# A change to a kernel

A Trainium2 kernel in raw Bass. Each change is traced through the code before it is run; then its result is given, and at the end why.

## The inputs

From the reference program:

~~~python
D_MODEL = 1024
BATCH = 1
SEQ = 512
DEPTH = 2
GRID_W = 64
CTX_LEN = 256
D_MIX = D_MODEL
D_FOURIER = D_MIX // 2
FOURIER_GROUPS = 8
FOURIER_GW = D_FOURIER // FOURIER_GROUPS
D_MLSTM = D_MIX - D_FOURIER
MLSTM_HEADS = 4
MLSTM_HD = D_MLSTM // MLSTM_HEADS
N_GATE = 4 * MLSTM_HEADS
D_IN = D_FOURIER + 2 * D_MLSTM + N_GATE
CONV_K = 3
CHUNK = 128
D_FF = 2816
N_MOD = 9
FFN_RES = 0.5
EPS = 1e-6
kernel_name = "hybrid_fourier_mlstm_macaron_dit"
_drawn_inputs = setup_inputs
def setup_inputs(seed: int = 0) -> dict:
    key = jax.random.key(seed)
    ks = jax.random.split(key, 20)
    nrm = lambda k, shape, s: jax.random.normal(k, shape, jnp.float32) * s
    forget_bias = jnp.linspace(3.0, 6.0, MLSTM_HEADS, dtype=jnp.float32)
    gb = nrm(ks[14], (DEPTH, 4, MLSTM_HEADS), 0.1)
    gb = gb + jnp.stack([jnp.zeros_like(forget_bias), forget_bias,
                         jnp.zeros_like(forget_bias), forget_bias])[None]
    return {
        "x": nrm(ks[0], (BATCH, SEQ, D_MODEL), 1.0),
        "c": nrm(ks[1], (BATCH, D_MODEL), 1.0),
        "ctx": nrm(ks[2], (BATCH, CTX_LEN, D_MODEL), 1.0),
        "c_ctx": nrm(ks[3], (D_MODEL,), 1.0),
        "w_ada": nrm(ks[4], (DEPTH, D_MODEL, N_MOD * D_MODEL), 0.5 * D_MODEL ** -0.5),
        "b_ada": nrm(ks[5], (DEPTH, N_MOD * D_MODEL), 0.02),
        "norm_w": 1.0 + nrm(ks[6], (DEPTH, 6, D_MODEL), 0.05),
        "w_ff_in": nrm(ks[7], (DEPTH, 2, D_MODEL, 2 * D_FF), D_MODEL ** -0.5),
        "w_ff_out": nrm(ks[8], (DEPTH, 2, D_FF, D_MODEL), D_FF ** -0.5),
        "w_in": nrm(ks[9], (DEPTH, D_MODEL, D_IN), D_MODEL ** -0.5),
        "w_fmix": nrm(ks[10], (DEPTH, FOURIER_GROUPS, FOURIER_GW, FOURIER_GW), FOURIER_GW ** -0.5),
        "conv_w": nrm(ks[11], (DEPTH, CONV_K, CONV_K, D_MLSTM), (CONV_K * CONV_K) ** -0.5),
        "conv_b": nrm(ks[12], (DEPTH, D_MLSTM), 0.02),
        "w_qkv": nrm(ks[13], (DEPTH, 3, MLSTM_HEADS, MLSTM_HD, MLSTM_HD), MLSTM_HD ** -0.5),
        "gate_b": gb,
        "mlstm_norm_w": 1.0 + nrm(ks[15], (DEPTH, D_MLSTM), 0.05),
        "w_out": nrm(ks[16], (DEPTH, D_MIX, D_MODEL), D_MIX ** -0.5),
    }
def setup_inputs(seed=0):
    import zlib
    import numpy as np
    out = dict(_drawn_inputs(seed))
    spreads = {}
    factors = {'conv_b': 3.072, 'mlstm_norm_w': 4.469}
    for name, (base, spread) in spreads.items():
        noise = np.random.default_rng([zlib.crc32(name.encode()), seed]).standard_normal(out[name].shape)
        drawn = base * np.exp(spread * noise) if base else spread * noise
        out[name] = __import__('jax').numpy.asarray(drawn.astype(out[name].dtype))
    for name, factor in factors.items():
        out[name] = (out[name] * factor).astype(out[name].dtype)
    return out
~~~

## The kernel

This version passes the check below. Parts that the changes do not touch are left out, as marked.

~~~python
from contextlib import ExitStack, contextmanager
import numpy as np
import concourse.bass as bass
from concourse import mybir
F32 = mybir.dt.float32
F32R = mybir.dt.float32r
BF16 = mybir.dt.bfloat16
ALU = mybir.AluOpType
ACT = mybir.ActivationFunctionType
AX_X = mybir.AxisListType.X
P = 128
D = 1024
KC = D // P
SEQ, CTX = 512, 256
TOK = SEQ + CTX
NT, NTL = TOK // P, SEQ // P
DEPTH = 2
D_FF = 2816
FC = D_FF // P
HEADS, HD = 4, 128
GW = 384
GT = GW // P
# ... lines 23 to 26 left out
START = 1
# ... lines 28 to 47 left out
ST = FC - LEAD
def plan():
    subs = []
    units = iter([(n, n // 4 + 4, n % 4) for n in range(4 * (DEPTH * HALVES - 4))])
    slot = hj = y = done = proj = mix = gate = fast = 0
    xn = NT
    for l in range(DEPTH):
        for j in range(3):
# ... lines 56 to 59 left out
            k_slots = 4 if kind == "mix" else FC // 2
# ... lines 61 to 112 left out
def tiles_of(sub):
    first = sub["groups"][0]
    return [list(range(first)), list(range(first, sum(sub["groups"])))]
def streams(half):
    return 1 if half >= (DEPTH - 1) * HALVES + 10 else 2
def build(nc, x_in, w_ada0, w_ada_t, c_row_in, norm_w, w_ff_in, w_ff_out, w_in, w_gates, w_out, w_qkv, cvec_in, gate_b_in,
          b_col_in, nw_col_in, convw_in, convb_in, hn_w_in, fmix_in, dft_l_in, dft_c_in, dft_g_in, tri_in, x_out, out):
    ctx = ExitStack()
    with ctx:
# ... lines 122 to 144 left out
        gate_row = sb("gate_row", [P, 2, D])
# ... lines 146 to 156 left out
        stat = sb("stat", [P, 6, 8])
# ... lines 158 to 162 left out
        ps = ctx.enter_context(nc.psum_tensor("ps", [P, 8, 512], F32))
# ... lines 164 to 212 left out
        def ys(i):
            return at(A_YS + i * D, D) if i < 3 else at(A_H + HG + KC * HB + (i - 3) * D, D)
# ... lines 215 to 276 left out
        S = {}
# ... lines 278 to 327 left out
        def psum_tile(i):
            return ps[:, 2 * i:2 * i + 2, :].rearrange("p b n -> p (b n)")
# ... lines 330 to 351 left out
        def mixer_act(act, sub, split_w, first_out):
# ... lines 353 to 356 left out
            def evac(ch):
                n = n0 + ch // 2 + (1 if ch >= 4 else 0)
                act.wait_ge(S["w_used"], 2 * n + ch % 2 + 1 + START)
# ... lines 360 to 463 left out
        def mixer_dve(dve, own, sub, split_w, first_out):
# ... lines 465 to 491 left out
            def gates_copy():
                dve.wait_ge(S["w_used"], 2 * (n0 + 3) + START)
# ... lines 494 to 523 left out
            def gates_m():
# ... lines 525 to 527 left out
                for d in range(2):
                    for h in range(HEADS):
                        sl = slice(d * 32 + h, d * 32 + h + 21, 4)
                        ins = nc.vector.tensor_tensor_scan(m0[:, sl], rmax0[:, sl], btot0[:, sl], 0.0, ALU.max, ALU.add)
# ... lines 532 to 535 left out
            def gates_rows():
# ... lines 537 to 540 left out
                nc.vector.tensor_scalar(d_row[0:64], m_row[0:64], -1.0, cols[0:64, 0:1], ALU.mult, ALU.add)
                nc.vector.tensor_scalar(nm_row[0:64], m_row[0:64], -1.0, None, ALU.mult)
                nc.vector.tensor_scalar(rw_row[0:64], r_row[0:64], cols[0:64, 1:2], None, ALU.subtract).then_inc(S["g_rows"], 1)
            def gates_arg():
                dve.wait_ge(S["g_T"], m + 1)
                nc.vector.scalar_tensor_tensor(out=em_arg, in0=ps[:, 7, 0:64], scalar=-1.0, in1=b_tok, op0=ALU.mult,
# ... lines 547 to 565 left out
            def values(h, d):
                if d == 0:
                    dve.wait_ge(S["qkv_sb"], 4 * (4 * m + h) + 4)
                nc.vector.tensor_tensor(wv[:, d], vtok, wst[:, d, :, h].unsqueeze(2).to_broadcast([P, NT, HV]), ALU.mult).then_inc(S["wv_sb"], 1)
            def states(h, d):
# ... lines 571 to 574 left out
                for k in range(NT - 1):
                    col = scan_col(d, k, h)
                    ins = nc.vector.scalar_tensor_tensor(out=cst[:, d, k + 1, :], in0=cst[:, d, k, :], scalar=dec[:, col:col + 1],
                                                         in1=ps[:, 4 + k // 3, (k % 3) * HV:(k % 3 + 1) * HV],
                                                         op0=ALU.mult, op1=ALU.add)
# ... lines 580 to 582 left out
            def scores(h, d):
# ... lines 584 to 586 left out
                for g in range(2):
                    nt = len(outs[g])
                    wg = wt[:, d, g * GT:g * GT + nt, :].rearrange("p t n -> p (t n)")
                    ins = nc.vector.tensor_tensor(wg, wg, ps[:, g, 0:nt * P], ALU.mult)
                ins.then_inc(S["p_sb"], 1)
            def gather(h, d):
                md = 2 * (4 * m + h) + d
                parts = [(g, len(outs[g]), num[:, d, g * GT:g * GT + len(outs[g]), :]) for g in range(2)]
                dve.wait_ge(S["inter_mm"], md + 1)
                for g, nt, ng in parts:
                    ins = nc.vector.tensor_tensor(ng, ps[:, inter_bank[d] + g, 0:nt * HV].rearrange("p (t n) -> p t n", n=HV),
                                                  wi[:, d, g * GT:g * GT + nt, h].unsqueeze(2).to_broadcast([P, nt, HV]), ALU.mult)
# ... lines 599 to 604 left out
                for g, nt, ng in parts:
                    ins = nc.vector.tensor_tensor(ng, ng, ps[:, intra_bank[d] + g, 0:nt * HV].rearrange("p (t n) -> p t n", n=HV), ALU.add)
# ... lines 607 to 609 left out
            def combine(h):
# ... lines 611 to 613 left out
                link(nc.vector.scalar_tensor_tensor(out=den[:, 1, :, 0:n_out], in0=dn, scalar=-1.0, in1=dn, op0=ALU.mult, op1=ALU.max))
# ... lines 615 to 618 left out
                own.mark(nc.vector.tensor_tensor(hs, num[:, 0, 0:n_out, 0:HD], rd[0], ALU.mult))
                link(nc.vector.tensor_tensor(back, back, rd[1], ALU.mult))
                link(nc.vector.tensor_tensor(hs, hs, back, ALU.add))
# ... lines 622 to 627 left out
            def normed(h):
                dve.wait_ge(S["hstd"], 4 * m + h + 1)
                link(nc.vector.reciprocal(den[:, 0, 1, 0:n_out], den[:, 0, 0, 0:n_out]))
                for t in range(n_out):
                    ins = nc.vector.tensor_scalar(hsum(h)[:, t, :], hsum(h)[:, t, :], mv[:, t, 0:1], den[:, 0, 1, t:t + 1], ALU.subtract, ALU.mult)
                ins.then_inc(S["hn"], 1)
            def mixed(h):
                dve.wait_ge(S["hnT"], 4 * m + h + 1)
                for g in range(2):
                    w = len(outs[g]) * P
                    mg = mixT[:, g, 4 + h, 0:w]
                    ins = nc.vector.scalar_tensor_tensor(out=mg, in0=ps[:, 6 + g, 0:w], scalar=hn_w[:, l, h:h + 1], in1=mg,
                                                         op0=ALU.mult, op1=ALU.mult)
                ins.then_inc(S["mix_done"], 1)
            dve.wait_ge(S["w_used"], 2 * (n0 + 7) + START)
# ... lines 643 to 663 left out
        def head_out(pe, sub, h):
# ... lines 665 to 667 left out
            for t in range(n_out):
                ins = nc.tensor.transpose(ps[:, 6 + t // GT, (t % GT) * P:(t % GT + 1) * P], hsum(h)[:, t, :], ident[:])
            ins.then_inc(S["hnT"], 1)
        def mixer_pe(pe, sub, turn_late, banks_free):
            mm = nc.tensor.matmul
            m, n0 = sub["mix"], sub["slot"]
            outs = tiles_of(sub)
            n_out = sum(sub["groups"])
            ctx_out = n_out == NT
            def chunk(ch, groups):
                n = n0 + ch // 2 + (1 if ch >= 4 else 0)
                pe.wait_ge(S["w_lo"], n + 1 + START)
# ... lines 680 to 684 left out
                for k in range(KC):
                    for i, (w, xx) in enumerate(((hi, xn_hi), (hi, xn_lo), (lo, xn_hi))):
# ... lines 687 to 690 left out
                if groups != [0] or ch >= 4:
                    ins.then_inc(S["w_used"], 1)
            pe.wait_ge(S["xn_done"], sub["xn"] - GT)
            for i in range(GT):
# ... lines 695 to 698 left out
            turn_late(sub, GT - 1)
# ... lines 700 to 705 left out
            pe.wait_ge(S["w_lo"], n + 1 + START)
            hi = w_hi[n % 2][:, 0:KC * 16].rearrange("p (k j) -> p k j", k=KC)
            lo = w_lo[n % 2][:, 0:KC * 16].rearrange("p (k j) -> p k j", k=KC)
            for k in range(KC):
                for i, (xx, w) in enumerate(((xn_hi, hi), (xn_lo, hi), (xn_hi, lo))):
# ... lines 711 to 713 left out
            ins.then_inc(S["w_used"], 2)
            chunk(4, out_groups)
            pe.wait_ge(S["g_cp"], m + 1)
            for t in range(NT):
                ins = nc.tensor.transpose(ps[:, 7, t * 16:t * 16 + 16], acc[0:16, t // GT, (t % GT) * P:(t % GT + 1) * P], ident[0:16, 0:16])
# ... lines 719 to 738 left out
            for i, row in enumerate((m_row, d_row, rw_row)):
# ... lines 740 to 743 left out
            def project(h, a):
# ... lines 745 to 749 left out
                for g in range(2):
                    if a < 2:
                        w = (len(outs[g]) if a == 0 else GT) * P
                        ins = mm(ps[:, b0 + g, 0:w], qkv_w[:, a, h, :], convT[:, h, g * GW:g * GW + w], start=True, stop=True)
                    else:
                        for t in range(g * GT, (g + 1) * GT):
                            src = (convT if a == 2 else xmT)[:, h, t * P:(t + 1) * P]
                            ins = mm(ps[:, b0 + g, (t % GT) * P:(t % GT + 1) * P], src, qkv_w[:, a - 1, h, :],
                                     start=True, stop=True)
                ins.then_inc(S["qkv_mm"], 1)
            def maxima(h, d):
# ... lines 761 to 767 left out
                for g in range(2):
                    nt = len(outs[g])
                    mm(ps[:, b0 + g, 0:nt * P], ident_bf[:], mask[:, d, :].unsqueeze(1).to_broadcast([P, nt, P]), start=True, stop=False)
                    for i, t in enumerate(outs[g]):
# ... lines 772 to 775 left out
            def likeness(h):
# ... lines 777 to 780 left out
                for t in outs[0] + outs[1]:
                    sl = slice(t * P, (t + 1) * P)
                    ins = mm(ps[:, t // GT, (t % GT) * P:(t % GT + 1) * P], kT[:, sl], qT[:, sl], start=True, stop=True)
# ... lines 784 to 795 left out
            def inter(h, d):
# ... lines 797 to 799 left out
                for t in outs[0] + outs[1]:
                    g, i = t // GT, t % GT
# ... lines 802 to 804 left out
            def intra(h, d):
# ... lines 806 to 809 left out
                for t in outs[0] + outs[1]:
                    g, i = t // GT, t % GT
# ... lines 812 to 819 left out
            def dft(h):
# ... lines 821 to 823 left out
                for t in range(NTL):
                    ins = mm(ps[:, 7, :], xab[:, t, :], dft_l[:, t, :], start=(t == 0), stop=(t == NTL - 1))
                if ctx_out:
                    for t in range(2):
                        ins = mm(ps[:, 6, 0:CTX], xab[:, NTL + t, :], dft_c[:, t, :], start=(t == 0), stop=(t == 1))
                ins.then_inc(S["f_mm"], 1)
            def transform(h):
                pe.wait_ge(S["ab_sb"], 4 * m + h + 1)
                pe.wait_ge(S["folded"], 4 * m + h + 1)
                def tile(t):
                    return mixT[:, t // GT, h, (t % GT) * P:(t % GT + 1) * P]
                for b, t0, nt in ((6, 0, NTL), (7, NTL, NT - NTL))[:2 if ctx_out else 1]:
# ... lines 836 to 867 left out
        def _(sp):
            loop = plain_loop(sp)
            def load(n, par, src, width=SLOT, split=None):
                if not isinstance(n, int) or n >= 2:
                    sp.wait_ge(S["w_lo"], n - 1 + START)
                dst = raw[par][:, 0:width] if split is None else raw[par][:].rearrange("p (c n) -> p c n", c=split)
                sp.dma_start(dst, src).then_inc(S[f"w_raw{par}"], 16)
            def unit(count, half, u):
                l, h = divmod(half, HALVES)
                sp.wait_ge(S["ada_used"], 2 * count + START)
# ... lines 878 to 887 left out
            for sub in SUBS:
                l, j, n0 = sub["l"], sub["j"], sub["slot"]
                par0 = n0 % 2
                if sub["kind"] == "ffn":
# ... lines 892 to 896 left out
                    for k in ahead:
                        if k + 1 in ahead:
                            load(n0 + k + 1, (par0 + k + 1) % 2, w_ff_in[l, j // 2, k + 1 - LEAD])
                        if k == LEAD and sub["fast"] and sub["st"]:
# ... lines 901 to 903 left out
                        if sub["fast"] and k >= 2 * LEAD:
# ... lines 905 to 916 left out
                for g in range(len(sub["groups"])):
                    pb = (n0 + sub["in_slots"] + g * sub["k_slots"]) % 2
                    held = None
                    for s, n, par, what, st in out_steps(sub, g, loop, 0):
                        load(n, (pb + par) % 2, w[s], split=2)
                        if sub["fast"] and g == 0 and isinstance(s, int) and s == 1:
                            sp.wait_ge(S["prod"], 6 * ST * (sub["st"] + 1) - 1)
                            if sub["st"]:
                                sp.wait_ge(S["xs_out"], 16 * NT * sub["st"])
                            for t in range(NT):
                                sp.dma_start(x[:, t, :], (x_out if sub["st"] else x_in)[t]).then_inc(S["x_back"], 16)
# ... lines 928 to 930 left out
            for p_ in range(NTL):
                sp.wait_ge(S["x_new"], SUBS[-1]["y"] + p_ + 1)
                sp.dma_start(out[p_], x[:, p_, :]).then_inc(S["out_dma"], 16)
            sp.wait_ge(S["out_dma"], 16 * NTL)
        @block.gpsimd
        def _(pool):
# ... lines 937 to 943 left out
            def fold(sub, h):
                fold_tmp = junk[:].bitcast(F32)
                lat, low = mixT[:, 1, h, 0:P], mixT[:, 0, h, :]
                n = NTL * P // 2
# ... lines 948 to 950 left out
                nc.gpsimd.tensor_tensor(fold_tmp[:, 0:P], low[:, 1:P + 1], lat[:, P - 1::-1], ALU.add)
                steps.mark(nc.gpsimd.tensor_tensor(fold_tmp[:, P:n - 1], low[:, P + 1:n], low[:, GW - 1:n:-1], ALU.add))
# ... lines 953 to 957 left out
                if sum(sub["groups"]) == NT:
                    cx, c2 = mixT[:, 1, h, P:GW], fold_tmp[:, n:n + P - 1]
                    steps.mark(nc.gpsimd.tensor_tensor(c2, cx[:, 1:P], cx[:, CTX - 1:P:-1], ALU.add))
# ... lines 961 to 968 left out
            def rebuild(sub):
                pool.wait_ge(S["xn_done"], sub["xn"])
                for kh in range(2):
                    hi, lo = x_block(kh, 0)
                    nc.gpsimd.tensor_tensor(t_raw(kh), hi.bitcast(F32), lo.bitcast(F32), ALU.add).then_inc(S["t_x"], 1)
            def sums(sub, q, par, first=False, second=False):
                n, tq = q + (sub["slot"] + 2 * LEAD), q + ST * sub["st"]
                a11, a12, a21, a22 = (raw[par][:, i * HB:(i + 1) * HB] for i in range(4))
                s21 = s_sum(sub["slot"] % 2, first)
                pool.wait_ge(S[f"w_raw{par}"], n * 8 + (16 - 8 * par))
                if second:
                    pool.wait_ge(S["w_used"], 2 * (sub["slot"] + 2 * LEAD) + START)
                elif not first:
                    pool.wait_ge(S["q_lo"], tq * 3 - 1)
                adds.link(nc.gpsimd.tensor_tensor(s21[:, 1, :], a21, a22, ALU.add))
                adds.mark(nc.gpsimd.tensor_tensor(a21, a11, a21, ALU.subtract))
                nc.gpsimd.tensor_tensor(s21[:, 0, :], s21[:, 1, :], a11, ALU.subtract).then_inc(S["s_sum"], 1)
                pool.wait_ge(S["s_sum"], tq * 2 + 1)
                pool.wait_ge(S["q_lo"], tq * 3 + 1)
                nc.gpsimd.tensor_tensor(a12, a12, s21[:, 0, :], ALU.subtract).then_inc(S["s_sum"], 1)
            pool.wait_ge(S["x_in"], 16 * NT)
            for sub in SUBS:
                if sub["fast"]:
                    par0 = sub["slot"] % 2
                    rebuild(sub)
                    sums(sub, 0, par0, first=True)
                    sums(sub, 1, 1 - par0, second=True)
# ... lines 996 to 1009 stand in the diff
            def split_w(n, par, width=SLOT):
                if isinstance(n, int) and n >= N_SLOTS:
                    return
                act.wait_ge(S[f"w_raw{par}"], n * 8 + (16 - 8 * par))
                if not isinstance(n, int) or n >= 2:
                    act.wait_ge(S["w_used"], n * 2 - 2 + START)
                nc.scalar.activation(w_hi[par][:, 0:width], raw[par][:, 0:width], ACT.Copy).then_inc(S["w_hi"], 1)
            def hj(sub, g, c, hs, b):
                if g == 0:
                    if sub["kind"] == "ffn":
                        act.wait_ge(S["h_done"], sub["proj"] + sub["in_slots"] if sub["final"] else c + (sub["proj"] + LEAD + 1))
# ... lines 1021 to 1024 left out
                act.wait_ge(S["w_used"], hs - 3 + START)
                w = sub["groups"][g] * P
                nc.scalar.activation(split_h(sub, b)[0][:, 0:w], hidden(sub, g, c), ACT.Copy).then_inc(S["hj_hi"], 1)
            def stage(sub, g, s):
                tiles, y0, x0 = tiles_of(sub)[g], sub["y"] + g * GT, sub["xn"] + g * GT
                a, b, _, c, _ = norm_work(sub, g, s)
                if b is not None and b != a:
                    prenorm_scale(x0 + b, tiles[b], b)
                if c is not None:
                    prenorm_split(x0 + c, tiles[c], turn_bank(sub["next"], c) if g else 6)
                if a is not None:
                    if not sub["final"]:
                        act.wait_ge(S["x_new"], y0 + s + 1)
                        prenorm_stat(x0 + s, tiles[s], s)
                if b is not None and b == a:
                    prenorm_scale(x0 + b, tiles[b], b)
            def prenorm_stat(xi, t, i):
                nc.scalar.activation(dummy, x[:, t, :], ACT.Square, scale=1.0 / 32,
                                     accum_out=stat[:, i, 3:4]).then_inc(S["act_ms2"], 1)
                act.wait_ge(S["act_ms2"], xi + 1)
                nc.scalar.activation(stat[:, i, 4:5], stat[:, i, 3:4], ACT.Sqrt, bias=eps[:, 0:1]).then_inc(S["std2"], 1)
            def prenorm_scale(xi, t, i):
                act.wait_ge(S["rs2"], xi + 1)
                nc.scalar.activation(ys(i), x[:, t, :], ACT.Copy, scale=stat[:, i, 5:6]).then_inc(S["xs"], 1)
# ... lines 1049 to 1052 left out
            def mean_square(yi, i, src):
                nc.scalar.activation(dummy, src, ACT.Square, scale=1.0 / 32, accum_out=stat[:, i, 0:1]).then_inc(S["y_sq"], 1)
                act.wait_ge(S["y_sq"], yi + 1)
                nc.scalar.activation(stat[:, i, 1:2], stat[:, i, 0:1], ACT.Sqrt, bias=eps[:, 0:1]).then_inc(S["std1"], 1)
            def evacuate(sub, g):
                n_end = sub["slot"] + sub["in_slots"] + (g + 1) * sub["k_slots"]
                for i in range(sub["groups"][g]):
                    if i < sub["groups"][g] - 1:
                        act.wait_ge(S["y_done"], sub["y_done"] + g * (GT - 1) + i + 1)
                    else:
                        act.wait_ge(S["w_used"], 2 * n_end + START)
                    mean_square(sub["y"] + g * GT + i, i, psum_tile(i))
            def load_constants(sub):
                l, j = sub["l"], sub["j"]
                if sub["y"]:
                    act.wait_ge(S["x_new"], sub["y"])
                nw = norm_w[l, 2 * j + 1:2 * j + 2, :]
                for s in range(2):
                    act.dma_start(gate_row[:, s, :], nw.to_broadcast([P, D])).then_inc(S["gate_in"], 16)
# ... lines 1072 to 1079 left out
            def first_out(sub):
                nb = sub["slot"] + sub["in_slots"]
# ... lines 1082 to 1095 left out
            for t in range(GT):
                prenorm_split(t, t, turn_bank((0, 0), t))
            def gate_silu(sub, k, n, f, s, groups):
                act.wait_ge(S["w_used"], n * 2 + 2 + START)
# ... lines 1100 to 1103 left out
            def lead(prev, sub):
                n0, late = sub["slot"], sub["late"]
                par0, x0 = n0 % 2, sub["xn"] - late
                tiles = tiles_of(prev)[1] if prev else list(range(GT, NT))
                def stat_(i):
                    if prev and i < late:
                        act.wait_ge(S["x_new"], sub["y"] - late + i + 1)
                        prenorm_stat(x0 + i, tiles[i], i)
                def scale_(i):
                    if prev and i < late:
                        prenorm_scale(x0 + i, tiles[i], i)
                def split_(i):
                    if i < late:
                        prenorm_split(x0 + i, tiles[i], turn_bank((sub["l"], sub["j"]), i))
# ... lines 1118 to 1127 left out
                if not sub["fast"]:
# ... lines 1129 to 1140 left out
            def t_hi(sub, i, a):
                act.wait_ge(S["t_f"], 6 * sub["st"] + a)
                nc.scalar.activation(t_block(i)[0], t_raw({1: 0, 3: 2, 2: 3, 4: 1}[i]), ACT.Copy).then_inc(S["t_hi"], 1)
            def pair_hi(sub, i, r, first=False):
                par0 = sub["slot"] % 2
# ... lines 1146 to 1149 left out
            def fast_in(sub):
                n0, st = sub["slot"], ST * sub["st"]
                par0, n1 = n0 % 2, n0 + 2 * LEAD
                for k, n, f, s in tail_steps(sub):
                    if k < 2 * LEAD - 1:
                        split_w(n + 1, (par0 + s + 1) % 2)
                    else:
                        act.wait_ge(S[f"w_raw{par0}"], n1 * 8 + (16 - 8 * par0))
                        act.wait_ge(S["w_used"], 2 * (n1 - 1) + START)
                        pair_hi(sub, 0, par0)
                        act.wait_ge(S["s_sum"], 2 * st + 1)
# ... lines 1161 to 1164 left out
                    if k == LEAD + 2:
                        if sub["st"]:
                            act.wait_ge(S["xs_out"], 16 * NT * sub["st"])
                        t_hi(sub, 1, 3)
                        t_hi(sub, 3, 4)
                act.wait_ge(S["w_used"], 2 * n1 + START)
                act.wait_ge(S["s_sum"], 2 * st + 2)
# ... lines 1172 to 1174 left out
                for q, s in fast_steps(sub, loop, 0):
                    tq, n = q + st, q + n1
# ... lines 1177 to 1205 left out
                    if not last:
                        act.wait_ge(S["w_used"], n * 2 + 2 + START)
                        pair_hi(sub, 3, r)
            prev = None
            for sub in SUBS:
                l, j, n0 = sub["l"], sub["j"], sub["slot"]
                par0 = n0 % 2
                if sub["kind"] == "ffn":
                    lead(prev, sub)
                    if sub["fast"]:
# ... lines 1216 to 1223 left out
                for g in range(len(sub["groups"])):
                    nb = n0 + sub["in_slots"] + g * sub["k_slots"]
# ... lines 1226 to 1232 left out
                    for s, n, par, what, st in out_steps(sub, g, loop, 0):
                        more = not (isinstance(s, int) and s == sub["k_slots"] - 1)
# ... lines 1235 to 1240 left out
                        if sub["fast"] and g == 0 and isinstance(s, int) and s == 0:
                            act.wait_ge(S["h_done"], sub["proj"] + sub["in_slots"])
                            load_constants(sub)
                        if st is not None:
                            stage(sub, 0, st)
                            done = st + 1
# ... lines 1247 to 1253 left out
                if sub["next"][1] == 1:
                    evacuate(sub, 1)
                    split_w(n0 + sub["in_slots"] + 2 * sub["k_slots"] + 1, (par0 + sub["in_slots"] + 1) % 2)
# ... lines 1257 to 1259 left out
        def _(dve):
            own = Count(dve, S["dve"])
            dve.sem_inc(S["w_lo"], START)
            dve.sem_inc(S["ada_used"], START)
            def split_w(n, par, width=SLOT):
# ... lines 1265 to 1267 left out
                if not isinstance(n, int) or n >= 2:
                    dve.wait_ge(S["w_used"], n * 2 - 2 + START)
                nc.vector.tensor_tensor(w_lo[par][:, 0:width], raw[par][:, 0:width], w_hi[par][:, 0:width].bitcast(F32),
                                        ALU.subtract).then_inc(S["w_lo"], 1)
            def hj(sub, g, c, q, hs, b):
# ... lines 1273 to 1275 left out
                dve.wait_ge(S["w_used"], hs - 3 + START)
                nc.vector.tensor_tensor(lo[:, 0:w], hidden(sub, g, c), hi[:, 0:w].bitcast(F32), ALU.subtract).then_inc(S["hj_lo"], 1)
            def unit(count, half, u):
# ... lines 1279 to 1282 left out
                for s in range(n_streams):
                    dve.wait_ge(S["ada_used"], count * 2 + (s + START))
                    ins = nc.vector.scalar_tensor_tensor(out=junk[:], in0=acc[:].rearrange("p a n -> p (a n)"), scalar=1.0,
                                                         in1=silu_row[:, s, :], op0=ALU.mult, op1=ALU.mult,
# ... lines 1287 to 1290 left out
            def add_bias(h, hl, src):
                bias = b_col[:, bass.ds(h * 4, 4)].unsqueeze(2).to_broadcast([P, 4, 2])
                dst = vecs[:, bass.ds(hl, 1), :, :].rearrange("p a c s -> p (a c) s")
                nc.vector.tensor_tensor(dst, src, bias, ALU.add).then_inc(S["fin_read"], 1)
            def finish_units(h, hl, units):
                dve.wait_ge(S["ada_used"], units * 2 + START)
# ... lines 1297 to 1300 left out
            def gate_half(sub, i, b0):
                dve.wait_ge(S["row_mm"], 2 * sub["gate"] + i + 1)
                dve.wait_ge(S["gate_in"], 32 * (sub["gate"] + 1))
                for s in range(2):
                    row = gate_row[:, s, i * HB:(i + 1) * HB]
                    ins = nc.vector.scalar_tensor_tensor(out=row, in0=ps[:, b0 + s, :], scalar=0.5 if sub["kind"] == "ffn" else 1.0,
                                                         in1=row, op0=ALU.mult, op1=ALU.mult)
                ins.then_inc(S["row_read"], 1)
            def make_mod(l, j):
# ... lines 1310 to 1312 left out
                own.link(nc.vector.scalar_tensor_tensor(
                    out=m_scale[:], in0=vecs[:, h + 2:h + 4].rearrange("p a c s -> p (a c) s"), scalar=1.0,
                    in1=nw_col[:, l, j, :].unsqueeze(2).to_broadcast([P, KC, 2]), op0=ALU.add, op1=ALU.mult))
            def prenorm_rs(xi, i):
                dve.wait_ge(S["std2"], xi + 1)
                nc.vector.reciprocal(stat[:, i, 5:6], stat[:, i, 4:5]).then_inc(S["rs2"], 1)
            def prenorm_mod(xi, t, b):
                s = 0 if t < NTL else 1
                tile = ps[:, b:b + 2, :].rearrange("p b (c w) -> p (b c) w", w=P)
                dve.wait_ge(S["xT"], xi + 1)
                own.link(nc.vector.tensor_tensor(tile, tile, m_scale[:, :, s].unsqueeze(2).to_broadcast([P, KC, P]), ALU.mult))
                nc.vector.tensor_tensor(tile, tile, m_shift[:, :, s].unsqueeze(2).to_broadcast([P, KC, P]),
                                        ALU.add).then_inc(S["modded"], 1)
            def prenorm_lo(xi, t, b):
                tile = ps[:, b:b + 2, :].rearrange("p b (c w) -> p (b c) w", w=P)
                dve.wait_ge(S["xn_hi"], xi + 1)
# ... lines 1329 to 1339 stand in the diff
                if c is not None and b == a:
                    prenorm_mod(x0 + c, tiles[c], turn_bank(sub["next"], c) if g else 6)
                if b is not None:
                    prenorm_rs(x0 + b, b)
                if c is not None and b != a:
                    prenorm_mod(x0 + c, tiles[c], turn_bank(sub["next"], c) if g else 6)
                if lo is not None:
                    prenorm_lo(x0 + lo, tiles[lo], turn_bank(sub["next"], lo) if g else 6)
# ... lines 1348 to 1353 stand in the diff
                nb = sub["slot"] + sub["in_slots"]
                for c in range(2):
                    hj(sub, 0, c, sub["hj"] + c, 2 * nb + c, nb % 2 * 2 + c)
            dve.wait_ge(S["consts"], 16 * 8)
            dve.wait_ge(S["pool_consts"], 2)
            nc.vector.tensor_copy(ident_bf[:], ident[:])
            nc.vector.tensor_scalar(mask[:], tri, -1.0, -NEG, ALU.add, ALU.mult).then_inc(S["dve_consts"], 1)
            for t in range(NT):
                prenorm_rs(t, t)
            for i in range(4):
                dve.wait_ge(S["rows_mm"], i + 1)
# ... lines 1365 to 1369 left out
            for i in range(GT + 1):
                if i < GT:
# ... lines 1372 to 1374 left out
            def gate_mul(sub, k, f, s, groups):
                dve.wait_ge(S["silu"], k + (sub["proj"] + 1))
                for part in in_parts(sub, groups):
                    b, col, _, wd = part
                    hd = gate_out(sub, f, part)
                    ins = nc.vector.tensor_tensor(hd, hd, ps[:, s * 4 + b + 1, col:col + wd], ALU.mult)
                ins.then_inc(S["h_done"], 1)
            def lead(prev, sub):
                n0, late = sub["slot"], sub["late"]
                par0, x0 = n0 % 2, sub["xn"] - late
                tiles = tiles_of(prev)[1] if prev else list(range(GT, NT))
                def rs_(i):
                    if prev and i < late:
                        prenorm_rs(x0 + i, i)
                def mod_(i):
                    if i < late:
                        prenorm_mod(x0 + i, tiles[i], turn_bank((sub["l"], sub["j"]), i))
                def lo_(i):
                    if i < late:
                        prenorm_lo(x0 + i, tiles[i], turn_bank((sub["l"], sub["j"]), i))
# ... lines 1395 to 1413 left out
            def t_add(sub, a, out, in0, in1, op):
                if a > 1:
                    dve.wait_ge(S["t_f"], 6 * sub["st"] + a - 1)
                nc.vector.tensor_tensor(t_raw(out), in0, in1, op).then_inc(S["t_f"], 1)
            def t_lo(sub, i, a):
                hi, lo = t_block(i)
                dve.wait_ge(S["t_hi"], 4 * sub["st"] + a)
                nc.vector.tensor_tensor(lo, t_raw({1: 0, 3: 2, 2: 3, 4: 1}[i]), hi.bitcast(F32), ALU.subtract).then_inc(S["t_lo"], 1)
            def pair_lo(sub, q, i, r, first=False):
                par0, tq = sub["slot"] % 2, q + ST * sub["st"]
                if i == 3:
                    dve.wait_ge(S["w_hi"], q + (sub["slot"] + 2 * LEAD + 1))
# ... lines 1426 to 1430 left out
            def fast_in(sub):
                n0, st = sub["slot"], ST * sub["st"]
                par0, n1 = n0 % 2, n0 + 2 * LEAD
                dve.wait_ge(S["xn_done"], sub["xn"])
                for i in range(2):
                    hi, lo = x_block(i, 1)
                    t_add(sub, i + 1, 2 + i, hi.bitcast(F32), lo.bitcast(F32), ALU.add)
                for k, n, f, s in tail_steps(sub):
# ... lines 1439 to 1443 left out
                    if k == LEAD:
                        dve.wait_ge(S["t_x"], 2 * sub["st"] + 1)
                        t_add(sub, 3, 0, t_raw(2), t_raw(0), ALU.subtract)
                        t_add(sub, 4, 2, t_raw(3), t_raw(2), ALU.subtract)
                    if k == LEAD + 1:
                        dve.wait_ge(S["t_x"], 2 * sub["st"] + 2)
# ... lines 1450 to 1461 left out
                for q in range(ST):
                    s, units = q % 2, sub["units_in"][q]
                    tq, f, n = q + st, q + LEAD, q + n1
# ... lines 1465 to 1470 left out
                    nc.vector.tensor_tensor(g_h, g_h, ps[:, d, 0:GW], ALU.add).then_inc(S["c11"], 1)
# ... lines 1472 to 1476 left out
                    nc.vector.tensor_tensor(p5, p5, ps[:, a, 0:GW], ALU.add).then_inc(S["c22"], 1)
# ... lines 1478 to 1482 left out
                    nc.vector.tensor_tensor(u_h, u_h, ps[:, b, 0:GW], ALU.add).then_inc(S["c12"], 1)
# ... lines 1484 to 1490 left out
                    dve.wait_ge(S["w_used"], n * 2 + 2 + START)
                    nc.vector.tensor_tensor(fast_out(0, f), g_h, ps[:, a, 0:GW], ALU.mult)
                    dve.wait_ge(S["silu"], n - n0 + (sub["proj"] + 1))
                    dve.wait_ge(S["c22"], tq + 1)
                    nc.vector.tensor_tensor(fast_out(1, f), u_h, p5, ALU.mult).then_inc(S["h_done"], 1)
# ... lines 1496 to 1498 left out
            for sub in SUBS:
                l, j, n0 = sub["l"], sub["j"], sub["slot"]
                par0 = n0 % 2
                if sub["kind"] == "ffn":
# ... lines 1503 to 1508 left out
                    if sub["fast"]:
# ... lines 1510 to 1518 left out
                for g in range(len(sub["groups"])):
                    nb = n0 + sub["in_slots"] + g * sub["k_slots"]
                    q0 = sub["hj"] + g * 2 * sub["k_slots"]
# ... lines 1522 to 1528 left out
                    for s, n, par, what, st in out_steps(sub, g, own.loop, 0):
                        more = not (isinstance(s, int) and s == sub["k_slots"] - 1)
# ... lines 1531 to 1540 left out
                        if st is not None:
                            stage(sub, 0, st)
                            done = st + 1
# ... lines 1544 to 1550 left out
                if sub["next"][1] == 1:
                    evacuate(sub, 1)
                    split_w(n0 + sub["in_slots"] + 2 * sub["k_slots"] + 1, (par0 + sub["in_slots"] + 1) % 2)
# ... lines 1554 to 1556 left out
        def _(pe):
            loop = plain_loop(pe)
            mm = nc.tensor.matmul
            pe.sem_inc(S["w_used"], START)
            def project_in(sub, n, par, b, groups=(0, 1)):
                pe.wait_ge(S["w_lo"], n + 1 + START)
                hi = w_hi[par][:].rearrange("p (c k n) -> p k c n", k=KC, c=2)
                lo = w_lo[par][:].rearrange("p (c k n) -> p k c n", k=KC, c=2)
                for c in range(2):
                    for k in range(KC):
                        for i, (w, xx) in enumerate(((hi, xn_hi), (hi, xn_lo), (lo, xn_hi))):
# ... lines 1568 to 1570 left out
                ins.then_inc(S["w_used"], 2)
            def product(par0, block_, xx, bank_, start):
                i = 2 * (block_ // 2)
                hi, lo = (w[:, (block_ - i) * HB:(block_ - i + 1) * HB] for w in pair_at(par0, block_ // 2))
                for k in range(4):
                    c = slice(k * P, (k + 1) * P)
                    for a, (w, x_) in enumerate(((hi, xx[0]), (hi, xx[1]), (lo, xx[0]))):
# ... lines 1578 to 1580 left out
            def fast_slot(sub, q, s):
                n0, tq = sub["slot"], q + ST * sub["st"]
# ... lines 1583 to 1589 left out
                pe.wait_ge(S["t_lo"], 4 * sub["st"] + 2)
# ... lines 1591 to 1594 left out
                pe.wait_ge(S["t_lo"], 4 * sub["st"] + 3)
# ... lines 1596 to 1599 left out
                pe.wait_ge(S["w_lo"], n + 1 + START)
                pe.wait_ge(S["t_lo"], 4 * sub["st"] + 4)
                pe.wait_ge(S["c22"], tq + 1)
                product(par0, 6, t_block(4), a, False).then_inc(S["w_used"], 2)
            def project_out(sub, g, s, n, par, q0, first, last):
# ... lines 1605 to 1607 left out
                pe.wait_ge(S["w_lo"], n + 1 + START)
                def part(i, c):
                    for a, (xx, w) in enumerate(((halves[c][0], hi), (halves[c][0], lo), (halves[c][1], hi))):
                        for hf in range(2):
                            ins = mm(ps[:, 2 * i + hf, :], xx[:, i * P:(i + 1) * P], w[:, c, hf * 512:(hf + 1) * 512],
                                     start=first and c == 0 and a == 0, stop=last and c == 1 and a == 2,
                                     skip_group_check=True)
                    return ins
                n_tiles = sub["groups"][g]
                if last or (first and g == 1):
                    pe.wait_ge(S["hj_lo"], s * 2 + (q0 + 2))
# ... lines 1619 to 1624 stand in the diff
                                ins.then_inc(S["w_used"], 1)
                        if last and i < n_tiles - 1:
                            ins.then_inc(S["y_done"], 1)
                    return
                for c in range(2):
                    pe.wait_ge(S["hj_lo"], s * 2 + (q0 + c + 1))
                    for i in range(n_tiles):
                        ins = part(i, c)
                    ins.then_inc(S["w_used"], 1)
            def gate_half(sub, i, b0):
                h = 6 * sub["j"] + 4 + i
# ... lines 1636 to 1643 left out
            def turn(xi, i, rows, b=6, before=0):
# ... lines 1645 to 1651 left out
                for c in range(KC):
                    ins = nc.tensor.transpose(ps[:, b + c // 4, (c % 4) * P:(c % 4 + 1) * P], ys(i)[:, c * P:(c + 1) * P], ident[:])
# ... lines 1654 to 1660 left out
                    ins = mm(ps[0:2, 5, :], silu_c[:, k, :], ada0(i)[:, k, :], start=(k == 0), stop=(k == KC - 1))
                ins.then_inc(S["rows_mm"], 1)
                pe.wait_ge(S["rows_sb"], i + 1)
                if i:
                    pe.wait_ge(S["fin_read"], i)
                for c in range(4):
                    ins = nc.tensor.transpose(ps[:, 6, GW + 2 * c:GW + 2 * c + 2], acc[0:2, i % 2, c * P:(c + 1) * P], ident[0:2, 0:2])
                ins.then_inc(S["fin_mm"], 1)
            def turn_late(sub, i):
                turn(sub["xn"] - sub["late"] + i, i if sub["y"] else GT + i, 2 * sub["gate"],
                     turn_bank((sub["l"], sub["j"]), i), min(i, 1))
# ... lines 1672 to 1677 stand in the diff
                pe.wait_ge(S["xn_done"], sub["xn"] - late)
                banks_free(sub, 1)
                project_in(sub, n0, par0, 0, (0,))
                turn_late(sub, 0)
                if late > 1:
                    banks_free(sub, 2)
                    turn_late(sub, 1)
                banks_free(sub, late)
                project_in(sub, n0 + 1, 1 - par0, 1, (0,))
                if late > 2:
                    turn_late(sub, 2)
# ... lines 1689 to 1693 left out
            for t in range(GT):
                turn(t, t, 0, turn_bank((0, 0), t), min(t, 1))
            for sub in SUBS:
                n0 = sub["slot"]
                par0 = n0 % 2
                if sub["kind"] == "ffn":
# ... lines 1700 to 1703 left out
                    if sub["fast"]:
# ... lines 1705 to 1709 left out
                        pe.wait_ge(S["c11"], ST * (sub["st"] + 1))
# ... lines 1711 to 1714 left out
                    pe.wait_ge(S["h_done"], sub["proj"] + sub["in_slots"] - (0 if sub["final"] else 1))
                else:
                    mixer_pe(pe, sub, turn_late, banks_free)
                for g in range(len(sub["groups"])):
                    nb = n0 + sub["in_slots"] + g * sub["k_slots"]
                    q0 = sub["hj"] + g * 2 * sub["k_slots"]
                    pb = nb % 2
                    done = 0
                    for s, n, par, what, st in out_steps(sub, g, loop, 0):
                        dyn = not isinstance(s, int)
                        project_out(sub, g, s, n, (pb + par) % 2, q0,
                                    first=(not dyn and s == 0), last=(not dyn and s == sub["k_slots"] - 1))
# ... lines 1727 to 1729 left out
                        if not sub["final"] and g == 0 and not dyn and s < 2:
                            if sub["kind"] == "ffn":
                                pe.wait_ge(S["h_done"], sub["proj"] + sub["in_slots"])
                            gate_half(sub, s, 6)
                        if st is not None and not sub["final"]:
                            t = norm_work(sub, 0, st)[2]
                            if t is not None:
                                turn(sub["xn"] + t, t, 2 * sub["gate"] + 2)
                            done = st + 1
# ... lines 1739 to 1742 left out
def kernel(x, c, ctx, c_ctx, w_ada, b_ada, norm_w, w_ff_in, w_ff_out, w_in, w_fmix, conv_w, conv_b, w_qkv, gate_b,
# ... lines 1744 to 1794 left out
    args["out"] = nc.dram_tensor("out", (NTL, P, D), F32, kind="ExternalOutput").ap()
# ... lines 1796 to 1798 left out
~~~

## The check

Each version is built for the chip and then run in the instruction-level simulator with its race detector on. The run must end, and the outputs must be finite and agree with the reference within bounds. A version can fail by a data race, a semaphore race, a deadlock, NaN or inf, wrong values, a read of memory that it has not written, or a refusal by the build. The simulator fills memory that was never written with NaN and refuses most reads of bytes that still belong to an earlier tile.

## Change 1, to the kernel above

~~~diff
--- before.py
+++ after.py
@@ -996,14 +996,9 @@
                     with adds.loop(ST // 2 - 1, 4) as i:
                         for s in range(2):
                             sums(sub, i * 2 + (2 + s), (par0 + s) % 2)
-                    pool.wait_ge(S["x_back"], 16 * NT * (sub["st"] + 1))
                 if sub["kind"] == "mix":
                     for h in range(HEADS):
                         fold(sub, h)
-                for tiles in tiles_of(sub):
-                    for i, t in enumerate(tiles):
-                        pool.wait_ge(S["gated"], sub["y"] + t + 1)
-                        nc.gpsimd.tensor_tensor(x[:, t, :], x[:, t, :], ys(i), ALU.add).then_inc(S["x_new"], 1)
         @block.scalar
         def _(act):
             loop = plain_loop(act)
@@ -1329,11 +1324,18 @@
                 nc.vector.tensor_tensor(xn_lo[:, :, t * P:(t + 1) * P], tile, xn_hi[:, :, t * P:(t + 1) * P].bitcast(F32),
                                         ALU.subtract).then_inc(S["xn_done"], 1)
             def residual(sub, g, i):
+                n_end = sub["slot"] + sub["in_slots"] + (g + 1) * sub["k_slots"]
+                if i < sub["groups"][g] - 1:
+                    dve.wait_ge(S["y_done"], sub["y_done"] + g * (GT - 1) + i + 1)
+                else:
+                    dve.wait_ge(S["w_used"], 2 * n_end + START)
+                t = tiles_of(sub)[g][i]
+                nc.vector.tensor_tensor(ys(i), psum_tile(i), gate_row[:, 0 if t < NTL else 1, :], ALU.mult).then_inc(S["gated"], 1)
                 dve.wait_ge(S["std1"], sub["y"] + g * GT + i + 1)
                 own.link(nc.vector.reciprocal(stat[:, i, 2:3], stat[:, i, 1:2]))
-                nc.vector.scalar_tensor_tensor(out=ys(i), in0=psum_tile(i), scalar=stat[:, i, 2:3],
-                                               in1=gate_row[:, 0 if tiles_of(sub)[g][i] < NTL else 1, :],
-                                               op0=ALU.mult, op1=ALU.mult).then_inc(S["gated"], 1)
+                dve.wait_ge(S["gated"], sub["y"] + g * GT + i + 1)
+                nc.vector.scalar_tensor_tensor(out=x[:, t, :], in0=ys(i), scalar=stat[:, i, 2:3], in1=x[:, t, :],
+                                               op0=ALU.mult, op1=ALU.add).then_inc(S["x_new"], 1)
             def stage(sub, g, s):
                 tiles, y0, x0 = tiles_of(sub)[g], sub["y"] + g * GT, sub["xn"] + g * GT
                 a, b, _, c, lo = norm_work(sub, g, s)
@@ -1348,6 +1350,8 @@
             def evacuate(sub, g):
                 if sub["y"] + g * GT:
                     dve.wait_ge(S["x_new"], sub["y"] + g * GT)
+                if sub["fast"]:
+                    dve.wait_ge(S["x_back"], 16 * NT * (sub["st"] + 1))
                 for i in range(sub["groups"][g]):
                     residual(sub, g, i)
             def first_out(sub):
@@ -1619,6 +1623,7 @@
                     for i in range(n_tiles):
                         if g == 1 and first:
                             pe.wait_ge(S["gated"], sub["y"] + i + 1)
+                            pe.wait_ge(S["std1"], sub["y"] + i + 1)
                         for c in range(2):
                             ins = part(i, c)
                             if i == n_tiles - 1:
@@ -1672,6 +1677,7 @@
             def banks_free(sub, k):
                 if sub["y"]:
                     pe.wait_ge(S["gated"], sub["y"] - sub["late"] + min(k, sub["late"]))
+                    pe.wait_ge(S["std1"], sub["y"] - sub["late"] + min(k, sub["late"]))
             def lead(sub):
                 n0, late, p0 = sub["slot"], sub["late"], sub["proj"]
                 par0 = n0 % 2
~~~

### Trace

1. Hunks, in order.
 - Pool: drops the wait `x_back >= 16*NT*(st+1)` and the loop that waited `gated`, added `ys(i)` into `x[:, t, :]` and incremented `x_new`.
 - `residual` (DVE): now waits `y_done` or `w_used`, writes `ys(i) = psum_tile(i) * gate_row`, increments `gated`, then waits `std1`, takes the reciprocal into `stat[:, i, 2:3]`, waits its own `gated`, and writes `x = ys * rstd + x`, incrementing `x_new`.
 - `evacuate` (DVE): for fast subs, waits `x_back`.
 - `project_out` (PE): adds a `std1` wait beside `gated`.
 - `banks_free` (PE): adds a `std1` wait beside `gated`.

2. Pool removal: which orderings leave with it? `gated` before reading `ys` is replaced by DVE's own wait `gated >= y + g*GT + i + 1`. The `x_back` wait reappears in `evacuate`. Pool's next work in a fast sub is `rebuild`, which has its own `pool.wait_ge(S["xn_done"], sub["xn"])`. `xn_done` for a tile follows `prenorm_lo`, `xT`, `xs`, `rs2` and `std2`, and `prenorm_stat` follows `x_new`. Hence `rebuild` still comes after every earlier residual. `fold` no longer trails the previous residuals on Pool; its printed operands are `mixT` and `junk`, and its own waits are left out. Nothing printed makes it depend on `ys` or `x`.

3. Counts. `gated`, `std1` and `x_new` each get one increment per tile. For sub y=0, groups of three: tile g=0,i=0 waits std1>=1 and gated>=1; g=0,i=2 waits 3; g=1,i=0 waits 0+3+0+1=4; g=1,i=2 waits 6. Each semaphore has one incrementing engine: DVE for `gated` and `x_new`, ACT for `std1`. Old and new producers of `x_new` do not coexist, since Pool's increment is gone.

4. PSUM readiness. For i=0 of three, DVE waits `y_done >= sub["y_done"] + g*2 + 1`; for i=1, +2; for i=2, `w_used >= 2*n_end + START`. These are literally the thresholds in ACT's `evacuate`. PE puts `y_done` on the last `part(i, 1)` matmul of tiles 0 and 1, and the last tile's final matmul raises `w_used`. The Trainium skill's TensorE page says matmuls complete in program order, so a tile is complete at its increment.

5. Does an early `gated` release a bank that ACT still reads? Formerly `gated` implied `std1`, because DVE waited `std1` before the PSUM read. Now it does not. PE's overwrites at the first step of group 1 wait both `gated` and `std1` at `y+i+1`. Those in the next sub's `lead` pass through `banks_free`, which waits both at `y - late + min(k, late)`. With late=3 and k=1, this frees tile 0, banks 0 and 1. ACT's Sqrt, carrying `std1`, is issued after `act.wait_ge(S["y_sq"], yi + 1)`, so it proves that the Square finished. Both printed releases are closed; mixer lines 695 to 698 and 700 to 705 are left out, though the function takes `banks_free`.

6. Do ACT and DVE now read one bank together? Both wake on the same count: ACT's Square reads `psum_tile(i)`, banks 2i and 2i+1, while DVE multiplies from those same banks. Nothing orders the two. The Trainium skill's PSUM page says that on hardware even two reads by different engines on one bank and quadrant raise a collision and can return wrong data. That is a real chip hazard introduced by the change. For the check, the bytes are only read by both, so no ordering of contents is violated; whether the simulator's detector also counts reads against reads as a bank conflict is not shown by any line. This stays the principal open risk.

7. Same-engine hazards in `residual`. The first `tensor_tensor` writes `ys(i)` and the final instruction reads it: the `gated` self-wait makes it complete. The reciprocal is read as a scalar by the final instruction: `own.link` is the kernel's wait idiom, used likewise before dependent instructions in `prenorm_mod`. The final instruction updates `x` in place, element against element. Its completion is `x_new`, which ACT awaits before `prenorm_stat` and SP awaits before the output DMA.

8. Can `stat[:, i, 1:2]` be overwritten before the reciprocal reads it? `gated` now precedes the reciprocal, so PE may start group 1 sooner. ACT writes that cell for group 1 only after group 1's tile is finished. PE's last step there needs `hj_lo >= s*2 + q0 + 2`, whose late increments come from DVE work for group 1. Moreover ACT's non-final `stage(sub, 0, s)` waits `x_new >= y0 + s + 1`, and `x_new` follows the reciprocal. These chains put the old read first. `stat[:, i, 2:3]` is rewritten only after `evacuate` waits `x_new >= y + g*GT`, so the older scalar read is over.

9. `ys(i)` reuse. ACT's `prenorm_scale` writes `ys(i)` after `rs2`, hence after `std2` and `x_new`: DVE's last `ys` read is complete. PE's `turn` reads it, and DVE's `prenorm_mod` waits `xT` before group 1's residual rewrites it. The write moved ahead of `std1`, but the PE gate still precedes it. Aliases of `A_YS` are not fully printed.

10. `x` in a fast sub. SP issues the restoring DMAs at group 0, step 1, after `prod` and, for st>0, `xs_out`. With st=0 the new wait is 16*6*1 = 96, exactly six tiles of 16; st=1 gives 192. `evacuate` waits it before the first `residual`, so no stale scratch is added. SP needs nothing from that evacuation, hence no cycle.

11. Other waits for a cycle: DVE waits `std1` after issuing `gated`; ACT's mean square needs only PE counts. PE waits `gated` and `std1` from tiles already finished. DVE's self-waits are on instructions already issued. `load_constants` overwrites `gate_row` after `x_new >= sub["y"]`, which implies the gating reads ended. No loop appears.

12. Operands and values. The first instruction has one PSUM input and one SBUF input, each [128, 1024], output fp32 SBUF; the second reads SBUF `ys` and `x`, both starting at partition 0, so the quadrants agree. `t` is bound before use, and row 0 or 1 of `gate_row` follows `t < NTL`. The product y·gate·rstd + x is unchanged up to fp32 rounding.

13. Weighing. Overwrites, counts, restoration of `x` and operand rules close on printed lines. The riskiest new access is DVE's multiply from `psum_tile(i)` beside ACT's Square; overwrites are closed by `pe.wait_ge(S["std1"], ...)`, while the concurrent reads are conflict-free only as data. The forecast is a pass, with a bank conflict between those reads as the main alternative.

Verdict before the run: it passes the check (chance of passing: 66 in 100).

### Result

The version failed with a data race.

~~~text
PsumBankConflict: PSUM bank conflict (core 0): DVE READ(ps) and the earlier Activation READ(ps) both use PSUM bank 0, partitions 0-31, and nothing orders them: the earlier instruction is Activation instruction #254 and engine DVE is only synchronized with Activation instructions through #253.
Prior Instruction I-1555 : ACT Activation wait:S[s_y_done]>=1 out=[dt.float32@arena_set+18432:[[29184, 128], [1, 1024]], dt.float32@stat_set:[[48, 128], [1, 1]]] in=[dt.float32@ps_set:[[4096, 128], [1, 1024]], 0, 0.03125, 0] func=ActivationFunctionType.Square  update:S[s_y_sq]++1
Current Instruction I-4486 : DVE TensorTensor wait:S[s_y_done]>=1 out=[dt.float32@arena_set+15360:[[29184, 128], [1, 1024]]] in=[dt.float32@ps_set:[[4096, 128], [1, 1024]], dt.float32@gate_row_set:[[2048, 128], [1, 1024]]] op=AluOpType.mult  update:S[s_gated]++1
~~~

## Trying a fix

Step 6 found it: DVE I-4486, the multiply into `ys(i)`, and Activation I-1555, the Square, both wait `y_done >= 1` and read PSUM bank 0. The multiply must wait for the Square's `y_sq`; `std1` would also hold it behind the Sqrt.

~~~diff
--- before.py
+++ after.py
@@ -1331,4 +1331,5 @@
                     dve.wait_ge(S["w_used"], 2 * n_end + START)
                 t = tiles_of(sub)[g][i]
+                dve.wait_ge(S["y_sq"], sub["y"] + g * GT + i + 1)
                 nc.vector.tensor_tensor(ys(i), psum_tile(i), gate_row[:, 0 if t < NTL else 1, :], ALU.mult).then_inc(S["gated"], 1)
                 dve.wait_ge(S["std1"], sub["y"] + g * GT + i + 1)
~~~

`mean_square` raises `y_sq` once per tile with the same index as `std1`, so the new threshold covers exactly the Square of this tile. The Sqrt touches only `stat`, and the Square of the next tile uses other banks. ACT needs nothing from this multiply to reach `y_sq`, so no cycle appears. The remaining risk is an ordering in left-out lines that the removed Pool loop supplied, around `junk` or an alias of `ys`. Chance of passing: 85 in 100.

The patched version passed the check.

The run confirms that `y_sq` orders this pair and that no further fault shows; the patched version was not run on a chip. The patch cures the fault and keeps the residual on DVE, giving up only the multiply's overlap with its own tile's Square. "The Sqrt touches only `stat`" is false: it also reads `bias=eps[:, 0:1]`, harmlessly.

## Why change 1 failed

The deciding rule stands in the skill's PSUM page and in the message: two engines on one bank and quadrant must be ordered, reads against reads included. Before the change, `dve.wait_ge(S["std1"], ...)` preceded the only PSUM read in `residual`, and so guarded the bank as well.

A chip could be harmed too: the page reports ScalarE-read with VectorE-read raising `PSUM_COLLISION`, with wrong data mostly returned.

The trace in hindsight. Step 6 found the exact pair, "Nothing orders the two", and cited the page that calls it an error. It kept the pair as "the principal open risk" but discounted it for the check because "the bytes are only read by both", and step 13 called the reads "conflict-free only as data". That treated the check as a detector of changed bytes, although it reports a PSUM bank conflict as a data race. The old order, `std1` before the bank read, was the hint.

Step 5 is right that PE's overwrites are closed, but those waits order PE after ACT and DVE, not DVE against ACT. In the patched version `gated` again implies that the Square is over, so the two added PE waits on `std1` are no longer needed to guard the banks. Step 8's phrase that the late `hj_lo` increments come "from DVE work for group 1" rests partly on lines left out; the `x_new` wait inside ACT's `stage` carries the printed part of that argument.

To carry over. When a change moves a VectorE read of PSUM ahead of its wait on ScalarE, check that every ScalarE access to the same bank and quadrant is still ordered before or after it, by a wait that covers the completion of whichever goes first. Two reads conflict there as well.
